# A change to a kernel

A Trainium2 kernel in raw Bass. Each change is traced through the code before it is run; then its result is given, and at the end why.

## The inputs

From the reference program:

~~~python
D_MODEL = 1024
BATCH = 1
SEQ = 256
DEPTH = 2
N_A_LAYERS = (DEPTH + 1) // 2
N_B_LAYERS = DEPTH // 2
DIFF_HEAD_DIM = 64
DIFF_V_DIM = 2 * DIFF_HEAD_DIM
DIFF_HEADS = D_MODEL // DIFF_V_DIM
MOBA_HEAD_DIM = 64
MOBA_HEADS = D_MODEL // MOBA_HEAD_DIM
MOBA_BLOCK = 256
MOBA_TOPK = 3
D_FF = 4 * D_MODEL
REL_BUCKETS = 32
REL_MAX_DIST = 128
REL_HEADS = 2 * DIFF_HEADS
Q_BLOCK = 128
DEEPNORM_ALPHA = (2 * DEPTH) ** 0.25
DEEPNORM_BETA = (8 * DEPTH) ** -0.25
LN_EPS = 1e-5
DEPTH_2 = 1
RET_HEADS = 4
RET_DK = 256
RET_DV = 256
RET_CHUNK = 128
MLA_HEADS = 8
MLA_NOPE = 128
MLA_ROPE = 64
MLA_V = 128
MLA_Q_LORA = 384
MLA_KV_LORA = 256
ATTN_BLOCK = 128
ROPE_THETA = 10000.0
N_GROUPS = 4
EXPERTS_PER_GROUP = 8
TOP_K = 2
D_EXPERT = 256
EPS = 1e-6
RET_QK_W = RET_HEADS * RET_DK
RET_V_W = RET_HEADS * RET_DV
MLA_V_W = MLA_HEADS * MLA_V
SPLITS = [RET_QK_W, RET_QK_W, RET_V_W, RET_V_W, MLA_Q_LORA, MLA_KV_LORA, MLA_ROPE, D_MODEL, D_MODEL]
IN_W = sum(SPLITS)
def setup_inputs(seed=0):
    out = dict(first_inputs(seed))
    for name, value in second_inputs(seed + 1).items():
        if name != "x":
            out[name + "_2"] = value
    return out
def setup_inputs(seed=0):
    import zlib
    import numpy as np
    out = dict(_drawn_inputs(seed))
    spreads = {}
    factors = {'lam_a': 8.0,
     'subln_a': 7.066,
     'b_ada_2': 2.784,
     'norm1_2': 6.261,
     'norm2_2': 4.839,
     'q_norm_2': 8.0,
     'kv_norm_2': 8.0,
     'b_grp_2': 6.046,
     'b_exp_2': 5.93,
     'final_norm_2': 2.834}
    for name, (base, spread) in spreads.items():
        noise = np.random.default_rng([zlib.crc32(name.encode()), seed]).standard_normal(out[name].shape)
        drawn = base * np.exp(spread * noise) if base else spread * noise
        out[name] = __import__('jax').numpy.asarray(drawn.astype(out[name].dtype))
    for name, factor in factors.items():
        out[name] = (out[name] * factor).astype(out[name].dtype)
    return out
~~~

## The kernel

This version passes the check below. Parts that the changes do not touch are left out, as marked.

~~~python
import math
from contextlib import ExitStack
import numpy as np
import concourse.bass as bass
from concourse import mybir
D = 1024
KT = D // 128
SEQ = 256
QT = SEQ // 128
D_FF = 4096
PAIRS = D_FF // 256
RING = 4
# ... lines 13 to 18 left out
EXPERTS = 32
SLOTS = 32
ROUNDS = SEQ // SLOTS
QUADS = EXPERTS // 4
CHUNKS = ROUNDS * QUADS
# ... lines 24 to 80 left out
def program(nc, A):
# ... lines 82 to 84 left out
    with ctx:
# ... lines 86 to 109 left out
        mod = sb("mod", [128, 6144])
# ... lines 111 to 115 left out
        with nc.sbuf_tensor("chunk_tabs", [128, 8 + 72], i32) as chunk_tabs:
            tabs = chunk_tabs
# ... lines 118 to 163 left out
        o_mla = mod[:, 0:2048].rearrange("p (q n) -> p q n", q=2)
# ... lines 165 to 177 left out
        sel, gsel = (carve(0, QT, 128) for _ in range(2))
        hid_e = carve(0, 256)
        silu_e = carve(0, 256)
        turned = carve(0, 512)
        y_hi, y_lo = (x_lo[:, 4 * i:4 * i + 4, :].rearrange("p (a b) t -> p a (b t)", a=2) for i in range(2))
        place_t = hid_hi[:, 0, 0, :]
        w3_slots = [stage[:, :, :].rearrange("p a b -> p (a b)"), mod[:, 0:2048], big[:, 0:2048], big[:, 2048:4096]]
        w2_slots = [big[:, 4096:6144], v_tm[:, :, :].rearrange("p a b -> p (a b)"), mod[:, 2048:4096],
                    o_tm[:, :, :].rearrange("p a b -> p (a b)")]
        upto = carve(1, QUADS, QUADS)
        steps_of = carve(1, QUADS, ROUNDS)
# ... lines 189 to 191 left out
        shift_f = carve(1, 72)
        passed = q_t[:, 0:3, :].rearrange("p a b -> p (a b)")[:, 0:576].rearrange("p (i s) -> p i s", s=QUADS)
# ... lines 194 to 198 left out
        gates, picked, posn = (carve(1, QT, EXPERTS) for _ in range(3))
        w_rt = carve(1, KT, 36)
        now = sb("now", [128, 8])
        gate_now = sb("gate_now", [128, 8])
        slot_gate = sb("slot_gate", [128, 1])
        warm = sb("warm", [128, 1])
        squares = scr[:, 0, 0:1024]
        y_f = [k_t[:, 4 * half:4 * half + 4, 128:256] for half in range(2)]
# ... lines 207 to 220 left out
        pp = ctx.enter_context(nc.psum_tensor("pp", [128, 2, 512], f32))
        tp = ctx.enter_context(nc.psum_tensor("tp", [128, 2, 512], f32))
        ret_bank = [acc[:, i, :] for i in (0, 2, 1, 3)]
        up_bank, turn_bank, y_bank = pp[:, 0, :], pp[:, 1, :], (tp[:, 0, :], tp[:, 1, :])
# ... lines 225 to 229 left out
        S = {n: sem(n) for n in """
# ... lines 231 to 234 left out
            dve_chain act_chain pool_chain lam_ready lam_exp lam_done c_silu ada_step ada_done mod_mm mod_done modc_done
# ... lines 236 to 239 left out
            sel_ready gsel_ready xe_ready xe_done w1_full w1_moved w1_used w3_used w2_used w3_full w2_full silu_done hid_done turn_ready turned_done y0_ready y0_scaled y1_scaled y0_done y1_done y0_low y1_low
# ... lines 241 to 271 left out
        def _(sp):
# ... lines 273 to 286 left out
            for layer in range(2):
# ... lines 288 to 301 left out
                down = A["w_down"][layer, :, :]
                def up_cols(j):
                    load(b + max(2 * j - 1, 0), up[:, :, 256 * j:256 * j + 256])
                def down_rows(j):
                    load(b + min(2 * j + 2, 31), down[j * 256:(j + 1) * 256, :].rearrange("(k p) n -> p k n", p=128))
# ... lines 307 to 335 left out
            def load_w1(s, e):
                load_part(w1_slots[:, (4 if s else 0) + e, :], w1[4 * s + e, :, :, :], w1_here[e] if s else S["w1_full"])
            def load_w3(s, e):
                load_part(w3_slots[e], w3[4 * s + e, :, :, :], S["w3_full"])
            def load_w2(s, e):
                load_part(w2_slots[e], w2[4 * s + e, :, :, :], S["w2_full"])
# ... lines 342 to 373 left out
            for s in range(1, QUADS):
                done = sp.value_load(tabs[0:1, s - 1:s], min_val=1, max_val=CHUNKS)
                sp.wait_ge(S["w3_used"], done)
                for e in range(4):
                    load_w3(s, e)
                sp.wait_ge(S["w2_used"], done)
                for e in range(4):
                    load_w2(s, e)
                if s + 1 < QUADS:
                    sp.wait_ge(S["w1_moved"], 4 * s + 1)
# ... lines 384 to 392 left out
        def _(pool):
# ... lines 394 to 407 left out
            pool.dma_start(lam_rows, bass.AP(A["lam_a"].tensor, 0, [[0, 128], [1, 256]])).then_inc(S["lam_in"], 16)
            pool.wait_ge(S["bias_copied"], 1)
            pool.dma_start(A["bias_dram"], bias_rows.unsqueeze(1).to_broadcast([16, COPIES, 512]))\
# ... lines 411 to 413 left out
            link(pool.memset(mod[:, :], 0.0))
            pool.dma_start(mod[0:1, :], A["b_ada_2"]).then_inc(S["badd_in"], 16)
            pool.wait_ge(S["bias_dram"], 16)
            t = A["bias_dram"].tensor
            for a in range(GROUPS):
                src = bass.AP(t, 127 + (512 - RUN) * a, [[512 - 1, RUN], [COPIES * 512, 16], [1, 256]])
# ... lines 420 to 427 left out
            def rows(src_g, src_b, i):
                pool.dma_start(rows_g, bass.AP(src_g.tensor, i * 1024, [[0, 128], [1, 1024]]))\
                    .then_inc(S["rowsg_in"], 16)
                pool.dma_start(rows_b, bass.AP(src_b.tensor, i * 1024, [[0, 128], [1, 1024]]))\
# ... lines 432 to 448 left out
            pool.dma_start(rows_g, bass.AP(A["norm2_2"].tensor, 0, [[0, 128], [1, 1024]]))\
                .then_inc(S["rowsg_in"], 16)
            pool.dma_start(rows_b, bass.AP(A["final_norm_2"].tensor, 0, [[0, 128], [1, 1024]]))\
# ... lines 452 to 457 left out
            pool.memset(turned, 0.0).then_inc(S["turned_done"], 1)
            pool.wait_ge(S["turned_done"], 1)
            pool.wait_ge(S["half_used"], half_index(B_WO + 3, 1) + 1)
            link(pool.tensor_copy(place_t, turned[:, 0:256]))
            pool.memset(slot_gate[:, :], 0.0).then_inc(S["w1_moved"], 1)
            pool.tensor_copy(y_lo[:, 0, :], turned).then_inc(S["y0_low"], 1)
            pool.tensor_copy(y_lo[:, 1, :], turned).then_inc(S["y1_low"], 1)
            pool.wait_ge(S["trips_ready"], 1)
            for s in range(1, QUADS):
                done = pool.value_load(tabs[0:1, s - 1:s], min_val=1, max_val=CHUNKS)
                pool.wait_ge(w1_here[0], 16 * s)
                pool.wait_ge(S["w1_used"], done)
                for e in range(4):
                    if e:
                        pool.wait_ge(w1_here[e], 16 * s)
                    pool.tensor_copy(w1_slots[:, e, :], w1_slots[:, 4 + e, :]).then_inc(S["w1_moved"], 1)
        @block.tensor
        def _(pe):
# ... lines 476 to 554 left out
            def tile_first_out(b, turn, filler, cuts=(0, 512, 1024)):
# ... lines 556 to 562 left out
                base = inputs[0]
                inputs[0] += 4
                busy(filler)
                pe.wait_ge(S["x_split"], base + 1)
                for j in range(4):
# ... lines 568 to 570 left out
                    if j == 1:
                        turn()
                pe.wait_ge(S["x_split"], base + 3)
# ... lines 574 to 577 left out
                for i in range(1, 4):
                    if i == 2:
                        pe.wait_ge(S["x_split"], base + 4)
# ... lines 581 to 752 left out
            def mlp(layer):
                b = B_MLP[layer]
                base = inputs[0]
                inputs[0] += 4
                def before(j):
                    if j < 2:
                        pe.wait_ge(S["x_split"], base + 3 + j)
# ... lines 760 to 770 left out
                def down(v):
                    pe.wait_ge(S["hid_ready"], PAIRS * layer + v + 1)
                    for j in range(4):
                        if j % 2 == 0:
                            half_ready(b + 2 * v + 2, j // 2)
                        for q in range(QT):
                            last = down_part(v, j, q)
                        if j % 2 == 1:
                            last.then_inc(S["half_used"], 1)
                up(0)
                for v in range(PAIRS - 1):
# ... lines 782 to 784 left out
                    down(v)
# ... lines 786 to 813 left out
            for part in range(2):
                for j in range(8):
                    at = 1024 * part + 128 * j
                    last = pe.matmul(pp[:, 0, 8 * part + j:8 * part + j + 1], mod[:, at:at + 128],
                                     con("ones")[:, 0:1], start=True, stop=True)
            last.then_inc(S["mod_mm"], 1)
            def mod_rows(part):
                if part:
                    pe.wait_ge(S["mod_done"], 2 * part)
                for half in range(2):
                    at = 2048 + 1024 * part + 512 * half
                    pe.matmul(pp[:, half, :], con("ones"), mod[:, at:at + 512], start=True, stop=True)\
# ... lines 826 to 1016 left out
                        emptied(turned_at - 2 + kt // 4)
                    pe.matmul(pp[:, q, 0:36], q_t[:, kt, q * 128:(q + 1) * 128], w_rt[:, kt, :],
                              start=(kt == 0), stop=False)
                return pe.matmul(pp[:, q, 0:36], con("ones", 1), brow[0:1, 0:36], start=False, stop=True)
            def residual_in(q):
                for half in range(2):
                    pe.matmul(acc[:, 2 * q + half, :], ident, h_tm[:, q, 512 * half:512 * half + 512],
                              start=True, stop=False)
            for q in range(QT):
                last = logits(q, turn_rows(q))
            last.then_inc(S["lg_ready"], 1)
            residual_in(0)
            pe.wait_ge(S["mask_ready"], 1)
            pe.matmul(pp[:, 0, 0:32], con("tri"), picked[:, 0, :], start=True, stop=True)
            pe.matmul(pp[:, 0, 32:64], con("ones"), picked[:, 0, :], start=True, stop=False)
            pe.matmul(pp[:, 0, 32:64], con("tri"), picked[:, 1, :], start=False, stop=True)
            pe.matmul(pp[:, 0, 64:96], con("ones"), picked[:, 0, :], start=True, stop=False)
            pe.matmul(pp[:, 0, 64:96], con("ones"), picked[:, 1, :], start=False, stop=True).then_inc(S["pos_ready"], 1)
            def gather(half):
                for j in range(4):
                    f = slice(512 * half + 128 * j, 512 * half + 128 * j + 128)
                    for q in range(QT):
                        last = pe.matmul(y_bank[half][:, 128 * j:128 * j + 128], u_tm[:, q, f], sel[:, q, :],
                                         start=(q == 0), stop=(q == 1))
                last.then_inc(S["xe_ready"], 1)
            pe.wait_ge(S["u_done"], QT)
            pe.wait_ge(S["sel_ready"], 1)
            gather(0)
            gather(1)
            residual_in(1)
            pe.wait_ge(S["trips_ready"], 1)
            chunks = pe.value_load(tabs[0:1, 7:8], min_val=QUADS, max_val=CHUNKS)
            def combine(half, stop=False, tiles=range(QT)):
                for q in tiles:
                    for y in (y_hi, y_lo):
                        last = pe.matmul(acc[:, 2 * q + half, :], place_t[:, 128 * q:128 * q + 128], y[:, half, :],
                                         start=False, stop=stop and y is y_lo)
                return last
            def up(part, weight):
                for kt in range(KT):
                    for e in range(4):
                        last = pe.matmul(up_bank[32 * e:32 * e + 32, 256 * part:256 * part + 256],
# ... lines 1059 to 1090 stand in the diff
                                             turned[:, 128 * f + 32 * e:128 * f + 32 * e + 32],
# ... lines 1092 to 1097 stand in the diff
            for q in range(QT):
                combine(1, stop=True, tiles=[q]).then_inc(S["sums_ready"], 1)
        @block.scalar
        def _(act):
            groups = [0]
            def copied(dsts, scales=None, shifts=None):
                g = groups[0]
                groups[0] += 1
                act.wait_ge(S["tp_ready"], g + 1)
                off = 0
                for i, dst in enumerate(dsts):
                    n = dst.shape[1] if len(dst.shape) == 2 else dst.shape[1] * dst.shape[2]
                    src = tp[:, g % 2, off:off + n]
                    if len(dst.shape) == 3:
                        src = src.rearrange("p (a b) -> p a b", a=dst.shape[1])
                    if scales is None:
                        last = act.activation(dst, src, ACT.Copy)
                    elif shifts is None:
                        last = act.activation(dst, src, ACT.Identity, scale=scales[i])
                    else:
                        last = act.activation(dst, src, ACT.Identity, scale=scales[i], bias=shifts[i])
                    off += n
                last.then_inc(S["tp_done"], 1)
            def to_feature_major(dst, scale=None, shift=None, fast=True):
                for q in range(QT):
                    for half in range(2):
                        fs = range(4 * half, 4 * half + 4)
                        if scale is None:
                            copied([dst[:, 4 * half:4 * half + 4, q * 128:(q + 1) * 128]])
                        else:
                            copied([dst[:, f, q * 128:(q + 1) * 128] for f in fs], [scale(f) for f in fs],
                                   None if shift is None else [shift(f) for f in fs])
            inputs = [0]
            plain = [0]
            def to_input_plain(scale=None, parts=None, count=4, out=x_hi, order=halves_of_tiles()):
                at = plain[0] % 4
                for place in (order[at:at + count] if parts is None else map(quarter, parts)):
                    g = groups[0]
                    groups[0] += 1
                    assert g == PLAIN[plain[0]]
                    plain[0] += 1
                    act.wait_ge(S["tp_ready"], g + 1)
                    dst = out[(slice(None),) + place]
                    src = tp[:, g % 2, :].rearrange("p (a b) -> p a b", a=dst.shape[1])
                    if scale is None:
                        last = act.activation(dst, src, ACT.Copy)
# ... lines 1144 to 1155 left out
            def high_part(b, k):
# ... lines 1157 to 1162 left out
                act.activation(shaped(high_half(b, k), raw), raw, ACT.Copy).then_inc(S["hi_ready"], 1)
# ... lines 1164 to 1177 left out
            act.activation(bias_rows, pp[0:16, 0, :], ACT.Copy).then_inc(S["bias_copied"], 1)
# ... lines 1179 to 1188 left out
            def attention(layer):
                b = B_ATT[layer]
                high(b + 2, n=2)
                if layer == 0:
                    act.wait_ge(S["vec_mm"], 1)
                    act.activation(vec[:, :], pp[:, 1, 0:128], ACT.Copy).then_inc(S["vec_done"], 1)
                high(b + 4)
                used(b + 3)
                act.activation(v_tm[:, 0, :], acc[:, 0:2, :].rearrange("p a b -> p (a b)"), ACT.Copy)
                act.activation(v_tm[:, 1, :], acc[:, 2:4, :].rearrange("p a b -> p (a b)"), ACT.Copy)\
# ... lines 1199 to 1206 left out
                def queries(i):
                    used(b + 4 + 2 * i)
                    act.activation(q_t[:, 2 * i:2 * i + 2, :].rearrange("p a b -> p (a b)"), pp[:, 0, :], ACT.Copy)\
# ... lines 1210 to 1213 left out
                def out(c):
                    if layer == 0:
                        act.wait_ge(S["o_ready"], c + 1)
                        act.activation(o_tm[:, :, 128 * c:128 * c + 128], head_banks(c)[:, :, 384:512], ACT.Copy)\
# ... lines 1218 to 1278 left out
            def norm_input(i, gain, shift):
                def scaled(*halves):
                    to_input(lambda f: column(gain, 8 * (i // 2) + f), lambda f: column(shift, 8 * (i // 2) + f),
                             halves)
                norm_root(i, 0)
                if i == 1:
                    scaled(0, 1)
                    norm_root(i, 1)
                    high(B_ATT[1] + 1)
                    scaled(0, 1)
                    return
                scaled(0)
                norm_root(i, 1)
                scaled(1)
                scaled(0, 1)
# ... lines 1294 to 1313 left out
            def mod_rows(part):
                for half in range(2):
                    at = 2048 + 1024 * part + 512 * half
                    act.wait_ge(S["mod_mm"], 2 * part + half + 2)
                    act.activation(mod[:, at:at + 512], pp[:, half, :], ACT.Copy).then_inc(S["mod_done"], 1)
# ... lines 1319 to 1346 left out
            for q in range(QT):
                act.activation(lat[:, q, 0:384], acc[:, 2 * q, 0:384], ACT.Copy)
                act.activation(lat[:, q, 384:640], acc[:, 2 * q + 1, 0:256], ACT.Copy)
                for x in range(2):
                    last = act.activation(lat[:, q, 640 + 128 * x:768 + 128 * x].rearrange("p (r c) -> p r c", r=4),
                                          acc[:, 2 * q + 1, 256 + 32 * x:288 + 32 * x].unsqueeze(1)
                                          .to_broadcast([128, 4, 32]), ACT.Copy)
# ... lines 1354 to 1363 left out
            for pair in range(4):
                act.wait_ge(S["uq_ready"], pair + 1)
                act.activation(qn_t[:, 2 * pair:2 * pair + 2, :].rearrange("p a b -> p (a b)"), pp[:, pair % 2, :],
                               ACT.Copy).then_inc(S["uq_done"], 1)
            act.wait_ge(S["uq_done"], 6)
            for pair in range(4):
                act.wait_ge(S["uq_ready"], 6 + pair + 1)
                act.activation(kn_t[:, 2 * pair:2 * pair + 2, :].rearrange("p a b -> p (a b)"), pp[:, pair % 2, :],
                               ACT.Copy).then_inc(S["uq_done"], 1)
            high(rqk_block(3))
            act.wait_ge(S["ukv_used"], 1)
            banks_out(v_mla, ACT.Copy, S["vmla_done"])
# ... lines 1376 to 1391 left out
            def values_out(half):
                used(B_RV + 2 * half + 1)
                act.wait_ge(S["rk_done"], 4)
                half_out(half, v_tm, ACT.Copy, S["rv_done"])
# ... lines 1396 to 1399 left out
            for h in range(4):
                act.wait_ge(S["y_ready"], h + 1)
                act.activation(o_tm[:, :, 256 * h:256 * h + 256], ret_bank[h].rearrange("p (a b) -> p a b", a=2),
                               ACT.Copy).then_inc(S["y_done"], 1)
# ... lines 1404 to 1435 left out
            mod_rows(3)
            high(B_MO + 2, n=2)
            used(B_RO + 3)
            to_input_plain(count=2, out=late_pair[0], order=tiles_of_halves())
            high(B_WO, n=2)
            to_input_plain(count=2, out=late_pair[0], order=tiles_of_halves())
            high(B_WO + 2, n=2)
            def router_squares(q):
                act.wait_ge(S["res_ready"], q + 1)
                act.activation(squares, h_tm[:, q, :], ACT.Square, accum_out=sv[:, 6 + q:7 + q])\
                    .then_inc(S["sq2_done"], 1)
            def router_root(q):
                act.wait_ge(S["r_stat"], 2 + q + 1)
                act.activation(rstd[:, q:q + 1], sr[:, q:q + 1], ACT.Sqrt).then_inc(S["r_rstd"], 1)
            def router_rows(q):
                act.wait_ge(S["u_ready"], q + 1)
                act.activation(u_tm[:, q, :].rearrange("p (k j) -> p j k", k=KT),
                               o_tm[:, q, :].rearrange("p (j k) -> p j k", k=KT), ACT.Copy).then_inc(S["u_done"], 1)
            def router_turned(q):
                for half in range(2):
                    copied([q_t[:, 4 * half:4 * half + 4, q * 128:(q + 1) * 128]])
            act.activation(warm[:, :], rstd[:, 0:1], ACT.Sqrt)
            router_squares(0)
            router_root(0)
            router_turned(0)
            router_rows(0)
            router_squares(1)
            router_root(1)
            router_turned(1)
            router_rows(1)
            act.wait_ge(S["lg_max"], 1)
            for q in range(QT):
                last = act.activation(group_exp[:, q, :], lg_groups[:, q, :], ACT.Exp, bias=group_top[:, q:q + 1],
                                      accum_out=group_sum[:, q:q + 1])
            last.then_inc(S["lg_exp"], 1)
            act.wait_ge(S["lg_m2"], 1)
            act.activation(ratio, gap, ACT.Exp).then_inc(S["lg_e2"], 1)
            def take_gathered(half):
                act.activation(xe[:, 4 * half:4 * half + 4, 0:128], y_bank[half].rearrange("p (a b) -> p a b", a=4),
                               ACT.Copy).then_inc(S["xe_done"], 1)
            for half in range(2):
                act.wait_ge(S["xe_ready"], half + 1)
# ... lines 1478 to 1500 stand in the diff
                act.activation(rstd[:, q:q + 1], sr[:, q:q + 1], ACT.Sqrt).then_inc(S["r_rstd"], 1)
        @block.vector
        def _(dve):
            n = [0]
            def link(ins):
                n[0] += 1
                ins.then_inc(S["dve_chain"], 1)
                dve.wait_ge(S["dve_chain"], n[0])
            def column(name, i=0):
                at = VEC[name][0] + i
                return vec[:, at:at + 1]
            def used(b):
                dve.wait_ge(S["half_used"], half_index(b, 1) + 1)
            inputs = [0]
            input_groups = [g + i for g in SHIFTED_AT for i in range(4)]
            plain = [0]
            def split_plain(scale=None, parts=None, count=4, out=x_pair, order=halves_of_tiles()):
                at = plain[0] % 4
                for place in (order[at:at + count] if parts is None else map(quarter, parts)):
                    g = PLAIN[plain[0]]
                    plain[0] += 1
                    dve.wait_ge(S["xh_ready"], plain[0])
                    hi, lo = out[0][(slice(None),) + place], out[1][(slice(None),) + place]
                    src = tp[:, g % 2, :].rearrange("p (a b) -> p a b", a=hi.shape[1])
                    if scale is None:
                        last = dve.tensor_tensor(lo, src, hi, ALU.subtract)
                    else:
                        last = dve.scalar_tensor_tensor(lo, src, scale, hi, ALU.mult, ALU.subtract)
                    last.then_inc(S["tp_split"], 1)
            def split_part():
                n = inputs[0]
                g, (q, half) = input_groups[n], divmod(n % 4, 2)
                inputs[0] += 1
                dve.wait_ge(S["tp_done"], turns_done(g))
                at = slice(4 * half, 4 * half + 4), slice(q * 128, (q + 1) * 128)
                link(dve.tensor_copy(x_hi[:, at[0], at[1]], x_f[:, n % 2, :, :]))
                dve.tensor_tensor(x_lo[:, at[0], at[1]], x_f[:, n % 2, :, :], x_hi[:, at[0], at[1]],
                                  ALU.subtract).then_inc(S["x_split"], 1)
            def split_input(n=4):
                for _ in range(n):
                    split_part()
            def low_part(b, k):
# ... lines 1543 to 1547 left out
                dve.tensor_tensor(shaped(low_half(b, k), raw), raw, shaped(high_half(b, k), raw),
                                  ALU.subtract).then_inc(S["lo_ready"], 1)
# ... lines 1550 to 1553 left out
            def ada(start, end):
                for i in range(start, end):
# ... lines 1556 to 1562 left out
                    part = mod[:, j * 1024:(j + 1) * 1024]
# ... lines 1564 to 1570 left out
            def mixing():
                dve.wait_ge(S["lam_exp"], 1)
                link(dve.tensor_tensor(lam_s[:, 0:1], lam_s[:, 3:4], lam_s[:, 2:3], ALU.subtract))
# ... lines 1574 to 1587 left out
            def attention(layer):
# ... lines 1589 to 1652 left out
                def heads_scale(first, last, count):
                    if layer == 0:
                        dve.wait_ge(S["osq_rstd"], count)
                        for q in range(QT):
                            o3 = o_tm[:, q, 128 * first:128 * last].rearrange("p (h d) -> p h d", d=128)
                            r = head_rstd[:, q, first:last].unsqueeze(2).to_broadcast([128, last - first, 128])
# ... lines 1659 to 1737 left out
            def layer_norm(i, b):
                if i:
                    dve.wait_ge(S["h_done"], i)
                def normalise(q):
                    dve.wait_ge(S["ln_rstd"], QT * i + q + 1)
                    dve.tensor_scalar(o_tm[:, q, :], o_tm[:, q, :], mv[:, q, 0:1], rstd[:, q:q + 1],
                                      ALU.subtract, ALU.mult).then_inc(S["ln_out"], 1)
# ... lines 1745 to 1757 left out
            def mlp(layer):
                b = B_MLP[layer]
                def square(v):
# ... lines 1761 to 1770 left out
                    dve.tensor_tensor(hid_lo[:, v % 2, :, :].rearrange("p a b -> p (a b)"), h, hi,
                                      ALU.subtract).then_inc(S["hid_ready"], 1)
# ... lines 1773 to 1796 left out
            def last_norm(q):
                link(dve.scalar_tensor_tensor(o_tm[:, q, :], o_tm[:, q, :], mv[:, q, 0:1], rows_g,
                                              ALU.subtract, ALU.mult))
# ... lines 1800 to 1831 left out
            def rotate(out1, out2, bank, cos, sin, done, count, tmp):
# ... lines 1833 to 1835 left out
                dve.tensor_tensor(a, x, cos.unsqueeze(1).to_broadcast([128, 2, 256]), ALU.mult)
                link(dve.tensor_tensor(b, x, sin.unsqueeze(1).to_broadcast([128, 2, 256]), ALU.mult))
                dve.tensor_tensor(out1, a[:, 0, :], b[:, 1, :], ALU.subtract)
                dve.tensor_tensor(out2, a[:, 1, :], b[:, 0, :], ALU.add).then_inc(done, 1)
                dve.wait_ge(done, count)
            tmp = mod[:, 0:1024].rearrange("p (a b) -> p a b", a=2)
# ... lines 1842 to 1889 left out
            def first(c):
                banks = acc[:, 2 * (c % 2):2 * (c % 2) + 2, 0:384]
                soft_first(16 + c, c % 2, ((slice(0, 384), banks,
                                            con("mask").unsqueeze(1).to_broadcast([128, 2, 384])),), MLA_SCALE)
# ... lines 1894 to 1937 left out
            for q in range(QT):
                for h in range(4):
                    j = 4 * q + h
                    cols = slice(256 * h, 256 * h + 256)
                    last = dve.tensor_scalar(o_tm[:, q, cols], o_tm[:, q, cols], mv[:, j, 0:1], rstd[:, j:j + 1],
                                             ALU.subtract, ALU.mult)
# ... lines 1944 to 1982 left out
            link(dve.scalar_tensor_tensor(mod[:, 4096:5120], mod[:, 4096:5120], 1.0, rows_g, ALU.add, ALU.mult))
# ... lines 1984 to 1992 left out
            def residual(q):
                bank = acc[:, 2 * q:2 * q + 2, :].rearrange("p a b -> p (a b)")
                link(dve.tensor_tensor(o_tm[:, q, :], bank, mod[:, 2048:3072], ALU.mult))
                dve.tensor_tensor(h_tm[:, q, :], h_tm[:, q, :], o_tm[:, q, :], ALU.add).then_inc(S["res_ready"], 1)
            def residual_half(q, half):
                cols = slice(512 * half, 512 * half + 512)
                link(dve.tensor_tensor(o_tm[:, q, cols], acc[:, 2 * q + half, :],
                                       mod[:, 2048 + 512 * half:2560 + 512 * half], ALU.mult))
                return dve.tensor_tensor(h_tm[:, q, cols], h_tm[:, q, cols], o_tm[:, q, cols], ALU.add)
            def scale(q):
                dve.wait_ge(S["res_ready"], q + 1)
                link(dve.tensor_tensor(o_tm[:, q, :], h_tm[:, q, :], mod[:, 4096:5120], ALU.mult))
            def shift(q):
                dve.wait_ge(S["r_rstd"], 2 + q + 1)
                dve.scalar_tensor_tensor(o_tm[:, q, :], o_tm[:, q, :], rstd[:, q:q + 1], mod[:, 3072:4096],
# ... lines 2008 to 2016 left out
            quads, rounds = (con("iota")[:, 0:n] for n in (QUADS, ROUNDS))
            link(dve.tensor_scalar(limits, rounds, float(SLOTS), None, ALU.mult))
            link(dve.tensor_tensor(upto, quads.unsqueeze(2).to_broadcast([128, QUADS, QUADS]),
                                   quads.unsqueeze(1).to_broadcast([128, QUADS, QUADS]), ALU.is_ge))
# ... lines 2021 to 2033 left out
            def of_groups(t):
                return t.unsqueeze(2).to_broadcast([128, 8, 8])
            def of_tiles(t):
                return t.unsqueeze(2).to_broadcast([128, QT, 4])
            order8 = con("order").unsqueeze(1).to_broadcast([128, 8, 8])
            order4 = con("order")[:, 0:4].unsqueeze(1).to_broadcast([128, QT, 4])
# ... lines 2040 to 2052 left out
            dve.tensor_tensor(gap, best2, best1, ALU.subtract).then_inc(S["lg_m2"], 1)
# ... lines 2054 to 2063 left out
            pos = pp[:, 0, 0:64].rearrange("p (q e) -> p q e", q=2)
            iota = con("iota")
            def by_slot(t):
                return t[:, :, :].rearrange("p q (e n) -> p (q e) n", e=4)
            def select():
                dve.tensor_tensor(by_slot(sel), iota[:, 1:SLOTS + 1].unsqueeze(1).to_broadcast([128, 8, SLOTS]),
                                  now[:, :].unsqueeze(2).to_broadcast([128, 8, SLOTS]), ALU.is_equal)\
                    .then_inc(S["sel_ready"], 1)
            def of_tile(t):
                return t[:, :].rearrange("p (q e) -> p q e", q=QT)
            link(dve.scalar_tensor_tensor(of_tile(now), pos[:, :, 0:4], 1.0, picked[:, :, 0:4], ALU.add, ALU.mult))
            select()
            dve.scalar_tensor_tensor(posn, pos, 1.0, picked, ALU.add, ALU.mult)
            totals = pp[:, 0, 64:96].rearrange("p (s e) -> p s e", e=4)
            link(dve.tensor_reduce(most, totals, AX.X, ALU.max))
            link(dve.scalar_tensor_tensor(steps_of, most.unsqueeze(2).to_broadcast([128, QUADS, ROUNDS]), 1.0,
                                          limits.unsqueeze(1).to_broadcast([128, QUADS, ROUNDS]), ALU.max, ALU.is_gt))
            link(dve.tensor_reduce(counts, steps_of, AX.X, ALU.add))
            link(dve.tensor_tensor(steps_of, upto, counts.unsqueeze(1).to_broadcast([128, QUADS, QUADS]), ALU.mult))
            ends, quad_f = tabs_f[:, 0:8], tabs_f[:, 8:80]
            link(dve.tensor_reduce(ends, steps_of, AX.X, ALU.add))
            every_end = ends.unsqueeze(1).to_broadcast([128, 72, QUADS])
            link(dve.tensor_tensor(passed, iota.unsqueeze(2).to_broadcast([128, 72, QUADS]), every_end, ALU.is_ge))
            link(dve.tensor_reduce(quad_f, passed, AX.X, ALU.add))
            link(dve.tensor_scalar(quad_f, quad_f, float(QUADS - 1), None, ALU.min))
            dve.tensor_copy(tabs[:, :], tabs_f).then_inc(S["trips_ready"], 1)
            link(dve.tensor_tensor(passed, passed, every_end, ALU.mult))
            link(dve.tensor_reduce(base_f, passed, AX.X, ALU.max))
            link(dve.tensor_tensor(shift_f, iota, base_f, ALU.subtract))
            link(dve.tensor_scalar(shift_f, shift_f, float(SLOTS), None, ALU.mult))
            dve.wait_ge(S["lg_e2"], 1)
            dve.wait_ge(S["lg_exp"], 1)
            dve.reciprocal(group_sum, group_sum)
            link(dve.tensor_scalar(first_gate, ratio, 1.0, None, ALU.add))
            dve.tensor_tensor(group_one, group_one, of_tiles(group_sum), ALU.mult)
            link(dve.reciprocal(first_gate, first_gate))
            link(dve.tensor_tensor(first_gate, first_gate, chosen, ALU.mult))
            link(dve.tensor_tensor(second_gate, first_gate, ratio, ALU.mult))
            dve.tensor_tensor(first_at, first_at, of_groups(first_gate), ALU.mult)
            link(dve.tensor_tensor(second_at, second_at, of_groups(second_gate), ALU.mult))
            link(dve.tensor_tensor(gates.rearrange(of_expert, e=8), first_at, second_at, ALU.add))
            link(dve.tensor_copy(of_tile(gate_now), gates[:, :, 0:4]))
# ... lines 2106 to 2140 stand in the diff
                fin[0] += 1
                ins.then_inc(S["final_chain"], 1)
                dve.wait_ge(S["final_chain"], fin[0])
            def final_half(q, half):
                dve.wait_ge(S["sums_ready"], 1 if half == 0 else 2 + q)
                return dve.bn_stats(st6[:, q, half, :], acc[:, 2 * q + half, :])
            def final_stats(q):
                flink(final_half(q, 1))
                flink(dve.bn_aggr(mv[:, q, :], st6[:, q, :, :].rearrange("p a b -> p (a b)")))
                flink(dve.scalar_tensor_tensor(sv[:, q:q + 1], mv[:, q, 0:1], mv[:, q, 0:1], mv[:, q, 1:2],
                                               ALU.mult, ALU.add))
                flink(dve.tensor_scalar(sv[:, q:q + 1], sv[:, q:q + 1], EPS, None, ALU.add))
                dve.reciprocal(sr[:, q:q + 1], sv[:, q:q + 1]).then_inc(S["r_stat"], 1)
            def final_rows(q):
                dve.wait_ge(S["r_rstd"], 4 + q + 1)
                for half in range(2):
                    cols = slice(512 * half, 512 * half + 512)
                    dve.scalar_tensor_tensor(h_tm[:, q, cols], acc[:, 2 * q + half, :], rstd[:, q:q + 1],
                                             rows_b[:, cols], ALU.mult, ALU.mult).then_inc(S["out_ready"], 1)
            final_half(0, 0)
            final_half(1, 0)
            final_stats(0)
            final_stats(1)
            final_rows(0)
            final_rows(1)
def constant_tables():
    f = np.float32
    t = {"ident": np.eye(128, dtype=f)}
    pos = np.arange(SEQ, dtype=f)
    def rope(dim, copies):
        inv = (f(10000.0) ** (-np.arange(0, dim, 2, dtype=f) / f(dim))).astype(f)
        angle = pos[None, :] * inv[:, None]
        return [np.tile(fn(angle.astype(f)).astype(f), (copies, 1)) for fn in (np.cos, np.sin)]
    t["cos_ret"], t["sin_ret"] = rope(256, 1)
    t["cos_mla"], t["sin_mla"] = rope(64, 4)
    log_gamma = np.log1p(-np.exp2(-5.0 - np.arange(4, dtype=f))).astype(f)
    rel = np.arange(SEQ, dtype=f)[None, :] - np.arange(128, dtype=f)[:, None]
    decay = [np.where(rel >= 0, np.exp(g * np.maximum(rel, 0)), 0) * 256 ** -0.5 for g in log_gamma]
    t["decay"] = np.concatenate(decay, axis=1)
    i = np.arange(128)
    t["tri"] = (i[:, None] < i[None, :]).astype(f)
    t["ones"] = np.ones((128, 128), f)
    t["iota"] = np.tile(np.arange(72, dtype=f), (128, 1))
# ... lines 2184 to 2214 left out
~~~

## The check

Each version is built for the chip and then run in the instruction-level simulator with its race detector on. The run must end, and the outputs must be finite and agree with the reference within bounds. A version can fail by a data race, a semaphore race, a deadlock, NaN or inf, wrong values, a read of memory that it has not written, or a refusal by the build. The simulator fills memory that was never written with NaN and refuses most reads of bytes that still belong to an earlier tile.

## Change 1, to the kernel above

~~~diff
--- before.py
+++ after.py
@@ -1059,32 +1059,18 @@
                                          xe[:, kt, 32 * e:32 * e + 32], weight(e, slice(256 * kt, 256 * kt + 256)),
                                          start=(kt == 0), stop=(kt == KT - 1))
                 return last
-            with pe.Fori(0, chunks) as i:
-                quad = pe.value_load(tabs[0:1, bass.ds(i + 8, 1)], min_val=0, max_val=QUADS - 1)
-                pe.wait_ge(S["w1_full"], 64)
-                pe.wait_ge(S["w1_moved"], quad * 4 + 1)
-                pe.wait_ge(S["xe_done"], i * 2 + 2)
+            def first_up():
                 up(0, lambda e, cols: w1_slots[:, e, cols]).then_inc(S["w1_used"], 1)
-                pe.wait_ge(S["w3_full"], quad * 64 + 64)
+            def third_up():
                 up(1, lambda e, cols: w3_slots[e][:, cols]).then_inc(S["w3_used"], 1)
-                pe.wait_ge(S["sel_ready"], i + 2)
-                pe.wait_ge(S["y0_low"], i + 1)
-                gather(0)
-                combine(0)
-                pe.wait_ge(S["y1_low"], i + 1)
-                combine(1)
-                pe.wait_ge(S["gsel_ready"], i + 1)
-                pe.wait_ge(S["hid_done"], i + 1)
+            def turn():
                 for f in range(2):
                     pe.transpose(turn_bank[:, 128 * f:128 * f + 128], hid_e[:, 128 * f:128 * f + 128], ident)
                 for q in range(QT):
                     last = pe.transpose(turn_bank[:, 256 + 128 * q:384 + 128 * q], gsel[:, q, :], ident)
                 last.then_inc(S["turn_ready"], 1)
-                gather(1)
-                pe.wait_ge(S["w2_full"], quad * 64 + 64)
-                pe.wait_ge(S["turned_done"], i + 2)
+            def down():
                 for half in range(2):
-                    pe.wait_ge(S["xe_done"], i * 2 + 3 + half)
                     for f in range(2):
                         for e in range(4):
                             last = pe.matmul(y_bank[half][32 * e:32 * e + 32, :],
@@ -1092,6 +1078,43 @@
                                              w2_slots[e][:, 1024 * f + 512 * half:1024 * f + 512 * half + 512],
                                              start=(f == 0), stop=(f == 1))
                     last.then_inc(S["y0_ready" if half == 0 else "w2_used"], 1)
+            pe.wait_ge(S["w1_full"], 64)
+            pe.wait_ge(S["w1_moved"], 1)
+            pe.wait_ge(S["xe_done"], 2)
+            first_up()
+            pe.wait_ge(S["w3_full"], 64)
+            third_up()
+            pe.wait_ge(S["sel_ready"], 2)
+            gather(0)
+            gather(1)
+            pe.wait_ge(S["gsel_ready"], 1)
+            pe.wait_ge(S["hid_done"], 1)
+            turn()
+            with pe.Fori(1, chunks) as i:
+                quad = pe.value_load(tabs[0:1, bass.ds(i + 8, 1)], min_val=0, max_val=QUADS - 1)
+                pe.wait_ge(S["w1_moved"], quad * 4 + 1)
+                pe.wait_ge(S["xe_done"], i * 2 + 2)
+                first_up()
+                quad_before = pe.value_load(tabs[0:1, bass.ds(i + 7, 1)], min_val=0, max_val=QUADS - 1)
+                pe.wait_ge(S["w2_full"], quad_before * 64 + 64)
+                pe.wait_ge(S["turned_done"], i + 1)
+                down()
+                pe.wait_ge(S["w3_full"], quad * 64 + 64)
+                third_up()
+                pe.wait_ge(S["sel_ready"], i + 2)
+                pe.wait_ge(S["y0_low"], i + 1)
+                gather(0)
+                combine(0)
+                pe.wait_ge(S["y1_low"], i + 1)
+                gather(1)
+                combine(1)
+                pe.wait_ge(S["gsel_ready"], i + 1)
+                pe.wait_ge(S["hid_done"], i + 1)
+                turn()
+            pe.wait_ge(S["w2_full"], 64 * QUADS)
+            pe.wait_ge(S["turned_done"], chunks + 1)
+            pe.wait_ge(S["xe_done"], chunks * 2 + 2)
+            down()
             pe.wait_ge(S["y0_low"], chunks + 1)
             combine(0, stop=True).then_inc(S["sums_ready"], 1)
             pe.wait_ge(S["y1_low"], chunks + 1)
@@ -1478,23 +1501,38 @@
                 take_gathered(half)
             act.wait_ge(S["trips_ready"], 1)
             chunks = act.value_load(tabs[0:1, 7:8], min_val=QUADS, max_val=CHUNKS)
-            with act.Fori(0, chunks) as i:
-                act.wait_ge(S["w3_used"], i + 1)
+            def take_hidden():
                 act.activation(silu_e, up_bank[:, 0:256], ACT.Silu).then_inc(S["silu_done"], 1)
-                act.wait_ge(S["xe_ready"], i * 2 + 3)
-                take_gathered(0)
-                act.wait_ge(S["turn_ready"], i + 1)
+            def take_turned():
                 act.activation(turned[:, 0:256], turn_bank[:, 0:256], ACT.Copy)
                 act.activation(turned[:, 256:512], turn_bank[:, 256:512], ACT.Copy,
                                accum_out=slot_gate[:, 0:1]).then_inc(S["turned_done"], 1)
+            def round_output(half):
+                act.activation(y_hi[:, half, :].rearrange("p (a b) -> p a b", a=4), y_f[half], ACT.Copy)\
+                    .then_inc(S[f"y{half}_done"], 1)
+            act.wait_ge(S["w1_used"], 1)
+            take_hidden()
+            act.wait_ge(S["xe_ready"], 3)
+            take_gathered(0)
+            act.wait_ge(S["xe_ready"], 4)
+            take_gathered(1)
+            act.wait_ge(S["turn_ready"], 1)
+            take_turned()
+            with act.Fori(1, chunks) as i:
+                act.wait_ge(S["w1_used"], i + 1)
+                take_hidden()
+                for half in range(2):
+                    act.wait_ge(S[f"y{half}_scaled"], i)
+                    round_output(half)
+                act.wait_ge(S["xe_ready"], i * 2 + 3)
+                take_gathered(0)
                 act.wait_ge(S["xe_ready"], i * 2 + 4)
                 take_gathered(1)
-                act.wait_ge(S["y0_scaled"], i + 1)
-                act.activation(y_hi[:, 0, :].rearrange("p (a b) -> p a b", a=4), y_f[0], ACT.Copy)\
-                    .then_inc(S["y0_done"], 1)
-                act.wait_ge(S["y1_scaled"], i + 1)
-                act.activation(y_hi[:, 1, :].rearrange("p (a b) -> p a b", a=4), y_f[1], ACT.Copy)\
-                    .then_inc(S["y1_done"], 1)
+                act.wait_ge(S["turn_ready"], i + 1)
+                take_turned()
+            for half in range(2):
+                act.wait_ge(S[f"y{half}_scaled"], chunks)
+                round_output(half)
             act.activation(warm[:, :], slot_gate[:, :], ACT.Sqrt)
             for q in range(QT):
                 act.wait_ge(S["r_stat"], 4 + q + 1)
@@ -2106,35 +2144,69 @@
             dve.wait_ge(S["trips_ready"], 1)
             chunks = dve.value_load(tabs[0:1, 7:8], min_val=QUADS, max_val=CHUNKS)
             base = n[0]
-            with dve.Fori(0, chunks) as i:
+            def gated():
+                dve.tensor_tensor(by_slot(gsel), by_slot(sel), gate_now[:, :].unsqueeze(2).to_broadcast([128, 8, SLOTS]),
+                                  ALU.mult).then_inc(S["gsel_ready"], 1)
+            def next_slots(at, quad):
+                dve.tensor_copy(of_tile(gate_now), gates[:, :, bass.ds(quad * 4, 4)])
+                dve.tensor_tensor(of_tile(now), posn[:, :, bass.ds(quad * 4, 4)],
+                                  shift_f[:, at].unsqueeze(2).to_broadcast([128, QT, 4]), ALU.subtract)\
+                    .then_inc(S["dve_chain"], 1)
+            def hidden():
+                by_row, by_part = "p (j k) -> p j k", "p (k j) -> p j k"
+                dve.tensor_tensor(hid_e.rearrange(by_part, k=2), silu_e.rearrange(by_row, k=2),
+                                  up_bank[:, 256:512].rearrange(by_row, k=2), ALU.mult).then_inc(S["hid_done"], 1)
+            def scaled(half):
+                last_row = mod[:, 5120 + 512 * half:5632 + 512 * half].rearrange("p (a b) -> p a b", a=4)
+                dve.scalar_tensor_tensor(y_f[half], y_bank[half].rearrange("p (a b) -> p a b", a=4),
+                                         slot_gate[:, 0:1], last_row, ALU.mult, ALU.mult)\
+                    .then_inc(S[f"y{half}_scaled"], 1)
+            def rest_output(half):
+                dve.tensor_tensor(y_lo[:, half, :].rearrange("p (a b) -> p a b", a=4), y_f[half],
+                                  y_hi[:, half, :].rearrange("p (a b) -> p a b", a=4), ALU.subtract)\
+                    .then_inc(S[f"y{half}_low"], 1)
+            quad = dve.value_load(tabs[0:1, 9:10], min_val=0, max_val=QUADS - 1)
+            gated()
+            dve.wait_ge(S["gsel_ready"], 1)
+            next_slots(slice(1, 2), quad)
+            dve.wait_ge(S["dve_chain"], base + 1)
+            dve.wait_ge(S["xe_ready"], 2)
+            select()
+            dve.wait_ge(S["silu_done"], 1)
+            dve.wait_ge(S["w3_used"], 1)
+            hidden()
+            dve.wait_ge(S["turned_done"], 2)
+            dve.tensor_scalar(place_t, turned[:, 256:512], 0.0, None, ALU.is_gt)
+            with dve.Fori(1, chunks) as i:
                 quad = dve.value_load(tabs[0:1, bass.ds(i + 9, 1)], min_val=0, max_val=QUADS - 1)
                 dve.wait_ge(S["sel_ready"], i + 1)
-                dve.tensor_tensor(by_slot(gsel), by_slot(sel), gate_now[:, :].unsqueeze(2).to_broadcast([128, 8, SLOTS]),
-                                  ALU.mult).then_inc(S["gsel_ready"], 1)
+                gated()
                 dve.wait_ge(S["gsel_ready"], i + 1)
-                dve.tensor_copy(of_tile(gate_now), gates[:, :, bass.ds(quad * 4, 4)])
-                dve.tensor_tensor(of_tile(now), posn[:, :, bass.ds(quad * 4, 4)],
-                                  shift_f[:, bass.ds(i + 1, 1)].unsqueeze(2).to_broadcast([128, QT, 4]), ALU.subtract)\
-                    .then_inc(S["dve_chain"], 1)
+                next_slots(bass.ds(i + 1, 1), quad)
                 dve.wait_ge(S["dve_chain"], i + (base + 1))
                 dve.wait_ge(S["xe_ready"], i * 2 + 2)
                 select()
+                dve.wait_ge(S["y0_ready"], i)
+                scaled(0)
+                dve.wait_ge(S["y0_done"], i)
+                rest_output(0)
+                dve.wait_ge(S["w2_used"], i)
+                scaled(1)
+                dve.wait_ge(S["y1_done"], i)
+                rest_output(1)
                 dve.wait_ge(S["silu_done"], i + 1)
-                by_row, by_part = "p (j k) -> p j k", "p (k j) -> p j k"
-                dve.tensor_tensor(hid_e.rearrange(by_part, k=2), silu_e.rearrange(by_row, k=2),
-                                  up_bank[:, 256:512].rearrange(by_row, k=2), ALU.mult).then_inc(S["hid_done"], 1)
+                dve.wait_ge(S["w3_used"], i + 1)
+                hidden()
                 dve.wait_ge(S["turned_done"], i + 2)
                 dve.tensor_scalar(place_t, turned[:, 256:512], 0.0, None, ALU.is_gt)
-                for half in range(2):
-                    dve.wait_ge(S["y0_ready" if half == 0 else "w2_used"], i + 1)
-                    last_row = mod[:, 5120 + 512 * half:5632 + 512 * half].rearrange("p (a b) -> p a b", a=4)
-                    dve.scalar_tensor_tensor(y_f[half], y_bank[half].rearrange("p (a b) -> p a b", a=4),
-                                             slot_gate[:, 0:1], last_row, ALU.mult, ALU.mult)\
-                        .then_inc(S[f"y{half}_scaled"], 1)
-                    dve.wait_ge(S[f"y{half}_done"], i + 1)
-                    dve.tensor_tensor(y_lo[:, half, :].rearrange("p (a b) -> p a b", a=4), y_f[half],
-                                      y_hi[:, half, :].rearrange("p (a b) -> p a b", a=4), ALU.subtract)\
-                        .then_inc(S[f"y{half}_low"], 1)
+            dve.wait_ge(S["y0_ready"], chunks)
+            scaled(0)
+            dve.wait_ge(S["y0_done"], chunks)
+            rest_output(0)
+            dve.wait_ge(S["w2_used"], chunks)
+            scaled(1)
+            dve.wait_ge(S["y1_done"], chunks)
+            rest_output(1)
             dve.wait_ge(S["rowsb_in"], 80)
             fin = [0]
             def flink(ins):
~~~

### Trace

1. The hunks, in order.
- PE: the loop becomes a prologue for chunk 0, `Fori(1, chunks)` and an epilogue. It touches `up_bank` = `pp[:, 0, :]`, `turn_bank` = `pp[:, 1, :]`, `y_bank` = `tp[:, 0/1, :]` and `acc`. The prologue has no `combine`, and no wait on `y0_low` or `y1_low`.
- ACT: `take_hidden` now follows `w1_used` instead of `w3_used`. `round_output` for chunk i-1 moves into trip i, and its last instance into an epilogue.
- DVE: the same skew. `hidden` waits on `silu_done` and then `w3_used`. `scaled` and `rest_output` run one trip late.

2. Chunk counts. `turned_done` starts at 1 (Pool memset), and chunk c raises it to c+2. Trip i needs chunk i-1, so `turned_done >= i+1` is right. After the loop `chunks + 1` is right. `xe_done` is 2 after the first two gathers and 4 after the prologue. Trip 1 asks for 4, trip 5 asks for 12, and the epilogue asks for `2*chunks + 2`, which is the total. `xe_ready` reads 3 and 4 in the prologue, and 5 and 6 in trip 1. `y0_low` is 1 from Pool plus one per chunk, so `i + 1` in trip i covers chunk i-1. The counts agree.

3. Can the skew deadlock? Trip 1: PE runs `first_up` (w1_used 2), then `down` needs `turned_done >= 2`, given by ACT's prologue. DVE runs `select` on `xe_ready >= 4`, then `scaled(0)` on `y0_ready >= 1`. ACT runs `take_hidden`, then `round_output(0)` on `y0_scaled >= 1`. DVE `rest_output(0)` waits on `y0_done >= 1`. PE `gather(0)` gets `sel_ready >= 3` and `y0_low >= 2`. No cycle appears. At a quad change, SP waits on `w2_used >= done`. That comes from `down` in trip `done`, whose `first_up` needs only `w1_moved`, which Pool raises once `w1_used >= done`. The weights for that copy were loaded before SP's current wait. `third_up` in that trip needs w3, which SP loads after `w3_used >= done`, already reached. This closes too. `steps_of` gives every quad at least one chunk (`most` is raised to 1.0 by `ALU.max`), so the last chunk is in quad 7 and `64 * QUADS` is reachable.

4. Buffers carried across the skew.
- `xe`: rewritten by ACT after `xe_ready`, raised by a gather issued behind `first_up` on PE, where matmuls complete in program order. Closed.
- `hid_e`: DVE trip i rewrites it after `silu_done >= i+1`, which follows `w1_used`, which follows `turn` of the trip before. Closed.
- `gsel`: rewritten after DVE's previous `turned_done` wait. Closed.
- `slot_gate`: ACT rewrites it in `take_turned` after waiting for both `y*_scaled >= i`. Closed.
- `place_t`: DVE rewrites it after `turned_done >= i+2`, behind both combines of the trip. Closed.
- `y_bank`: `gather(0)` and `gather(1)` each follow the matching `_low` wait, and that increment comes after `scaled` has read the bank. Closed.

5. `up_bank`, PE against ACT. Prologue, PE: `first_up()`, `pe.wait_ge(S["w3_full"], 64)`, `third_up()`. ACT: `act.wait_ge(S["w1_used"], 1)`, then `act.activation(silu_e, up_bank[:, 0:256], ACT.Silu)`. Does anything hold `third_up` until that read is done? `third_up` writes `up_bank[32e:32e+32, 256:512]` for e = 0..3, so all four quadrants. `up_bank` is `pp[:, 0, :]`, 512 fp32 = 2 KiB, one bank. The columns differ, but the bank and quadrants are the same. Between the two groups PE waits only on `w3_full >= 64`, which is a DMA count. Nothing there waits on `silu_done`. The Trainium skill's PSUM page says a TensorE write and a ScalarE read of one bank × quadrant at once raise a collision even at disjoint columns. The removed `act.wait_ge(S["w3_used"], i + 1)` was the order.

6. The same in trip i. PE runs `first_up`, then `down`, then waits for `w3_full >= quad*64 + 64`, then runs `third_up`. `down` waits on `turned_done >= i+1`, which ACT raised before its `take_hidden` of trip i. So that wait does not cover the silu read. `down` takes time, but time is not an order. The pair stays open in every trip with w3 already loaded. DVE's `hidden` waits for `w3_used` and is ordered after `third_up`. The next `first_up` follows `hid_done`. Only ACT's read is open.

7. The zero copies on Pool. Pool runs `pool.memset(slot_gate...).then_inc(S["w1_moved"], 1)`, then `pool.tensor_copy(y_lo[:, 0, :], turned)` (y0_low) and the same for `y_lo[:, 1, :]` (y1_low). Does chunk 0 still wait for these two copies before `turned` is rewritten? PE's prologue waits for `w1_moved >= 1`, raised before the copies. It has no `y0_low >= 1` or `y1_low >= 1` any more. ACT's `take_turned` follows `turn_ready >= 1` and writes `turned[:, 0:256]` and `turned[:, 256:512]`. No wait on that path is raised by Pool after the copies, so Pool's read of `turned` and ACT's write are unordered. The old PE waited for both before `turn`.

8. The same copies against `rest_output`. In trip 1 DVE writes `y_lo[:, 0, :]` after `y0_done >= 1`. If chunk 1 is still in quad 0, PE's `w1_moved` wait is again 1. So the two writers of `y_lo` are unordered there as well. `y0_low >= 2` does need both increments, so the value reached is not ambiguous, but the write order is.

9. Operands. DVE's `shift_f[:, at]` with `slice(1, 2)` and the static `tabs[0:1, 9:10]` keep their shapes. `bass.ds(i + 7, 1)` at i = 1 reads entry 8, the quad of chunk 0. At i = 63 it reads 70, inside 80 columns. No new build limit shows.

10. Weighing. Counts and progress hold. Three unordered pairs remain: the silu read against `third_up` in one PSUM bank, in the prologue and every trip; ACT's write of `turned` against Pool's copies; and two writers of `y_lo`. The first is met earliest and rests on no unseen line. The forecast is a data race report, most likely the bank conflict on `pp[:, 0, :]`.

Verdict before the run: it fails with a data race (chance of passing: 4 in 100).

### Result

The version failed with a data race.

~~~text
PsumBankConflict: PSUM bank conflict (core 0): Activation READ(pp) and the earlier PE WRITE(pp) both use PSUM bank 4, partitions 0-31, and nothing orders them: the earlier instruction is PE instruction #5319 and engine Activation is only synchronized with PE instructions through #5310.
Prior Instruction I-6836 :  PE Matmult out=[dt.float32@pp_set+256:[[1024, 32], [1, 256]]] in=[dt.float32@stage_set+512:[[2048, 128], [1, 256]], dt.float32@k_t_set+512:[[2048, 128], [1, 32]]] start_tensor_calc=False stop_tensor_calc=False tile_size=(128, 32) tile_position=(0, 0) 
Current Instruction I-8420 : ACT Activation wait:S[w1_used]>=1 out=[dt.float32@scr_set+768:[[3072, 128], [1, 256]]] in=[dt.float32@pp_set:[[1024, 128], [1, 256]], 0, 1, 0] func=ActivationFunctionType.Silu  update:S[silu_done]++1
~~~

## Trying a fix

Steps 5 and 6 found it: PE #5319 is a `third_up` write, Activation is synchronized only through #5310, and `silu_done` must hold it back. Steps 7 and 8 found the zero-copy races, which PE waits on `y0_low` and `y1_low` before the first `turn()` must close.

~~~diff
--- before.py
+++ after.py
@@ -1084,8 +1084,11 @@
             first_up()
             pe.wait_ge(S["w3_full"], 64)
+            pe.wait_ge(S["silu_done"], 1)
             third_up()
             pe.wait_ge(S["sel_ready"], 2)
             gather(0)
             gather(1)
+            pe.wait_ge(S["y0_low"], 1)
+            pe.wait_ge(S["y1_low"], 1)
             pe.wait_ge(S["gsel_ready"], 1)
             pe.wait_ge(S["hid_done"], 1)
@@ -1101,4 +1104,5 @@
                 down()
                 pe.wait_ge(S["w3_full"], quad * 64 + 64)
+                pe.wait_ge(S["silu_done"], i + 1)
                 third_up()
                 pe.wait_ge(S["sel_ready"], i + 2)
~~~

ACT's `take_hidden` needs only `w1_used`, raised before the new wait, so no cycle forms, and `silu_done` stands at i before trip i. Pool raises both `_low` counts before any wait on the chunk loops, and DVE adds to them only after `down`. That orders the copies before ACT's write of `turned` and DVE's writes of `y_lo`. The remaining risk is a hazard in left-out lines or in the loop's register use, which looks small. Chance of passing: 88 in 100.

The patched version passed the check.

The pass confirms that, with both pairs of waits, no race or deadlock is reported; it does not prove either pair alone (not run on a chip). The patch cures the fault and keeps the skew and the early Silu: the Silu still runs before the second group, and `third_up` can no longer overlap its read in the same bank and quadrants. ACT's wait before `take_hidden` was another place to mend, through `w3_used`, which would give up the early Silu.

## Why change 1 failed

The deciding rule is in the Trainium skill's PSUM page: two engines' accesses must be ordered by bank and quadrant, not by address. In the passing kernel `act.wait_ge(S["w3_used"], i + 1)` put the Silu read behind the second group, and PE's waits on `y0_low` and `y1_low` put Pool's copies before the first turn.

A chip would be harmed too: the page reports error 1004 and wrong data for a colliding ScalarE read when the accesses overlap (not run here).

The trace in hindsight. The forecast was right. Step 5 decided it: same bank, all four quadrants, only a DMA count between the two groups.

False: step 3, "`first_up` needs only `w1_moved`"; in the loop it also waits for `xe_done` at `i * 2 + 2`. Step 4, "`gather(0)` and `gather(1)` each follow the matching `_low` wait"; the prologue's two gathers follow none. Neither touches the finding.

The result confirms the prologue pair; the loop pair of step 6 and the second fault of steps 7 and 8 were not reported, but the code supports both. The patched version orders them by PE's waits on `silu_done` at `i + 1` and on `y0_low` and `y1_low` at 1 before `turn`. The finding rests on no left-out line, but step 3's "The weights for that copy were loaded before SP's current wait" does: the calls of `load_w1` are not printed.

To carry over. When a change lets a reader start after the first of two matmul groups that share a PSUM bank and a quadrant, check that the second group's writes are still ordered against the read, even at disjoint columns. When a loop is peeled, list the waits its prologue dropped.
